# A change to a kernel

A Trainium2 kernel in raw Bass for eight cores. Each change is traced through the code before it is run; then its result is given, and at the end why.

## The inputs

From the reference program:

~~~python
D_MODEL = 1024
BATCH = 8
SEQ = 2048
DEPTH = 2
HEAD_DIM = 64
HEADS_PER_GROUP = 4
DILATION_PATTERNS = ((128, 1), (512, 4), (2048, 16))
N_DIL_GROUPS = len(DILATION_PATTERNS)
N_ATTN_HEADS = N_DIL_GROUPS * HEADS_PER_GROUP
ATTN_WIDTH = N_ATTN_HEADS * HEAD_DIM
ATTN_OUT_WIDTH = HEADS_PER_GROUP * HEAD_DIM
POOL_WINDOWS = (2, 4, 8, 16)
POOL_GROUP_WIDTH = 128
POOL_WIDTH = len(POOL_WINDOWS) * POOL_GROUP_WIDTH
N_BRANCHES = 2
IN_WIDTH = 3 * ATTN_WIDTH + POOL_WIDTH + N_BRANCHES * D_MODEL
N_BUCKETS = 32
MAX_DISTANCE = 1024
N_EXPERT_GROUPS = 8
EXPERTS_PER_GROUP = 8
N_EXPERTS = N_EXPERT_GROUPS * EXPERTS_PER_GROUP
TOP_K_IN_GROUP = 2
D_EXPERT = 512
MOE_BLOCK = 128
EPS = 1e-6
NEG_INF = -1e30
def setup_inputs(seed: int = 0) -> dict:
    key = jax.random.key(seed)
    ks = jax.random.split(key, 16)
    f32 = jnp.float32
    nrm = lambda k, shape, fan_in: jax.random.normal(k, shape, f32) * (fan_in ** -0.5)
    return {
        "x": jax.random.normal(ks[0], (BATCH, SEQ, D_MODEL), f32),
        "rel_bias": jax.random.normal(ks[1], (N_BUCKETS, N_ATTN_HEADS), f32) * 0.3,
        "norm_mix_g": 1.0 + 0.02 * jax.random.normal(ks[2], (DEPTH, D_MODEL), f32),
        "w_in": nrm(ks[3], (DEPTH, D_MODEL, IN_WIDTH), D_MODEL),
        "pool_w": nrm(ks[4], (DEPTH, len(POOL_WINDOWS), POOL_GROUP_WIDTH, POOL_GROUP_WIDTH), POOL_GROUP_WIDTH),
        "pool_scale": 1.0 + 0.1 * jax.random.normal(ks[5], (DEPTH, POOL_WIDTH), f32),
        "w_proj_attn": nrm(ks[6], (DEPTH, ATTN_OUT_WIDTH, D_MODEL), ATTN_OUT_WIDTH),
        "w_proj_pool": nrm(ks[7], (DEPTH, POOL_WIDTH, D_MODEL), POOL_WIDTH),
        "w_out": nrm(ks[8], (DEPTH, D_MODEL, D_MODEL), D_MODEL),
        "norm_ffn_g": 1.0 + 0.02 * jax.random.normal(ks[9], (DEPTH, D_MODEL), f32),
        "w_router_group": nrm(ks[10], (DEPTH, D_MODEL, N_EXPERT_GROUPS), D_MODEL),
        "w_router_expert": nrm(ks[11], (DEPTH, N_EXPERT_GROUPS, D_MODEL, EXPERTS_PER_GROUP), D_MODEL),
        "w_gate_e": nrm(ks[12], (DEPTH, N_EXPERTS, D_MODEL, D_EXPERT), D_MODEL),
        "w_up_e": nrm(ks[13], (DEPTH, N_EXPERTS, D_MODEL, D_EXPERT), D_MODEL),
        "w_down_e": nrm(ks[14], (DEPTH, N_EXPERTS, D_EXPERT, D_MODEL), D_EXPERT),
        "norm_final_g": 1.0 + 0.02 * jax.random.normal(ks[15], (D_MODEL,), f32),
    }
~~~

## The kernel

This version passes the check below. Parts that the changes do not touch are left out, as marked.

~~~python
import math
import numpy as np
import concourse.bass as bass
import concourse.mybir as mybir
from concourse.bass_utils import run_bass_kernel_spmd
F32 = mybir.dt.float32
BF16 = mybir.dt.bfloat16
I32 = mybir.dt.int32
ALU = mybir.AluOpType
AF = mybir.ActivationFunctionType
AX = mybir.AxisListType
S_ = 2048
D = 1024
NT = 16
# ... lines 15 to 26 stand in the diff
def tok_slice(dil, sub, blk):
    st = sub + dil * 128 * blk
# ... lines 29 to 41 left out
        for step in range(1, NATT + 1):
# ... lines 43 to 48 left out
def build():
# ... lines 50 to 56 left out
    w_out_d = dt("w_out", [2, D, D])
    wr_d = dt("wr", [2, D, 72])
    wg_d = dt("w_gate_e", [2, 64, D, 512])
    wu_d = dt("w_up_e", [2, 64, D, 512])
    wd_d = dt("w_down_e", [2, 64, 512, D])
    gvec_d = dt("gvec", [128, 5, D])
# ... lines 63 to 70 stand in the diff
        if name not in sems:
            sems[name] = nc.alloc_semaphore(name)
        return sems[name]
    base = (nc.sbuf_base + 63) // 64 * 64
    def at(name, shape, d, off):
        return nc.alloc_sbuf_tensor_at(name, shape, d, offset=base + off)
    h = at("h", [128, NT, D], F32, 0)
# ... lines 78 to 90 stand in the diff
    A0 = P0 + 49152
    wh = [at("wh%d" % i, [128, 8, 3, 128], BF16, A0 + 6144 * i) for i in range(2)]
    qA0 = [at("qA0_%d" % i, [128, S_], BF16, A0 + 12288 + 4096 * i) for i in range(2)]
    q0B = [at("q0B_%d" % i, [128, S_], BF16, A0 + 20480 + 4096 * i) for i in range(2)]
    kAB = [at("kAB%d" % i, [128, S_], BF16, A0 + 28672 + 4096 * i) for i in range(2)]
# ... lines 96 to 107 left out
    wpp = at("wpp", [128, 4, D], BF16, Q0 + 8192)
    wo = at("wo", [128, 8, D], BF16, Q0 + 16384)
    wgt = [at("wgt%d" % i, [128, 8, 2, 128], BF16, Q0 + 32768 + 4096 * i) for i in range(2)]
    g0 = at("g0", [128, 512], F32, Q0 + 40960)
    g1 = at("g1", [128, 512], F32, Q0 + 43008)
# ... lines 113 to 146 stand in the diff
    Tb = [Bx[i][:].bitcast(BF16).rearrange("p (c n) -> p c n", c=8) for i in range(2)]
    sc_banks = [B[2], B[3], Bx[0]]
    pv_banks = [B[4], B[5], Bx[1]]
    ident = cf[:, C_ID:C_ID + 128]
    tri = cf[:, C_TRI:C_TRI + 128]
    ones = cf[:, C_ONE:C_ONE + 128]
    sel65 = cf[:, C_SEL:C_SEL + 64]
    iota64 = cf[:, C_IOTA:C_IOTA + 64]
    xtk = lambda tt: xnT[:, tt // 2, (tt % 2) * 1024:(tt % 2) * 1024 + 1024]
    sA = lambda j: smA[:, j, :]
    bc = lambda ap2, n: ap2.unsqueeze(2).to_broadcast([128, NT, n])
    order = list(attn_order())
# ... lines 159 to 166 stand in the diff
    def phase_end(eng, me):
        phase_no[me] += 1
# ... lines 169 to 173 left out
        for tt in range(NT):
# ... lines 175 to 180 left out
    def pe_attn(e, l):
        n_pp = 0
        e.wait_ge(sem("attn_clear"), 7 * (l + 1))
        for kind, a, b in order:
# ... lines 185 to 211 left out
            else:
                hd, u = a, b
                _, sub, blk, kts = units[u]
# ... lines 215 to 253 left out
        for k, what in enumerate(POOL_ORDER):
# ... lines 255 to 268 left out
    def pe_gate(e, l):
        for nm in ("wpa", "wpp", "wo"):
            e.wait_ge(sem(nm), 16 * (l + 1))
        for tb in range(4):
            tsl = slice(tb * 512, (tb + 1) * 512)
            for dc in range(8):
                it = tb * 8 + dc
                G = l * 32 + it
# ... lines 277 to 295 left out
                if dc > 0:
                    e.wait_ge(sem("gate_s1"), G)
# ... lines 298 to 301 left out
            for i in range(8):
                ti, nh = i // 2, i % 2
# ... lines 304 to 317 left out
    def pe_router(e, l):
        e.wait_ge(sem("wr"), 16 * (l + 1))
        for tt in range(NT):
            e.wait_ge(sem("xf"), l * NT + tt + 1)
            for half in range(2):
                if tt >= 2:
                    e.wait_ge(sem("xfT_act" if half == 0 else "xfT_dve"), l * NT + tt - 1)
                bk = 2 + 2 * (tt % 2) + half
                for c4 in range(4):
                    c = half * 4 + c4
                    t = e.transpose(out=B[bk][:, c4 * 128:(c4 + 1) * 128], in_=xf2[tt % 2][:, c * 128:(c + 1) * 128],
                                    identity=ident)
                t.then_inc(sem("xf_tp"), 1)
            if tt > 0:
# ... lines 332 to 337 stand in the diff
                o = B[half][:, t8 * 64:(t8 + 1) * 64]
# ... lines 339 to 395 stand in the diff
        for l in range(2):
            pe_norm(e, l)
# ... lines 398 to 410 left out
    def act_stats(e, n):
        for tt in range(NT):
            if n == 0:
                e.wait_ge(sem("h_in%d" % tt), 16)
            if tt >= 2:
                e.wait_ge(sem("ssq"), n * NT + tt - 1)
            e.activation(out=junk[tt % 2][:], in_=h[:, tt, :], func=AF.Square,
                         accum_out=ssq[:, tt:tt + 1]).then_inc(sem("ssq"), 1)
        e.wait_ge(sem("var"), n + 1)
        e.activation(out=rstd[:], in_=rstd[:], func=AF.Sqrt).then_inc(sem("root"), 1)
    def act_norm(e, l):
        for tt in range(0, NT, 2):
            e.wait_ge(sem("xn_tp"), l * NT + tt + 1)
            e.copy(out=xnT[:, :, tt * 128:(tt + 1) * 128], in_=Tb[0]).then_inc(sem("xnT_act"), 1)
    def act_attn(e, l):
        e.wait_ge(sem("attn_clear"), 7 * (l + 1))
        n_pp = 0
        for kind, a, b in order:
            if kind == "proj":
# ... lines 430 to 432 left out
                if i < 4:
# ... lines 434 to 436 left out
                    e.activation(out=q0B[p % 2][64:128, tsl], in_=pp[64:128, :], func=AF.Copy,
                                 scale=0.125).then_inc(sem("q_out"), 1)
# ... lines 439 to 447 left out
    def act_denom(e, l):
        for i in range(16):
# ... lines 450 to 454 left out
            e.activation(out=rec[0:64, :], in_=rec[0:64, :], func=AF.Exp, scale=-1.0).then_inc(sem("rec"), 1)
    def act_pool(e, l):
        e.wait_ge(sem("u_clear"), 2 * (l + 1))
        e.wait_ge(sem("pscale"), 16)
        for k, what in enumerate(POOL_ORDER):
# ... lines 460 to 462 left out
            for tb in range(4):
# ... lines 464 to 466 left out
                else:
                    t = e.activation(out=mixedT[:, g, tb * 512:(tb + 1) * 512], in_=B[tb][:], func=AF.Copy,
                                     scale=pscale[:, l * 4 + g:l * 4 + g + 1])
                t.then_inc(sem("pool_out"), 1)
    def act_gate(e, l):
        for it in range(32):
            G = l * 32 + it
            e.wait_ge(sem("gate_g0"), G + 1)
            if it > 0:
                e.wait_ge(sem("gate_t1"), G)
            e.activation(out=g0[:], in_=B[2][:], func=AF.Sigmoid).then_inc(sem("gate_s0"), 1)
            e.wait_ge(sem("gate_g1"), G + 1)
            if it > 0:
                e.wait_ge(sem("gate_t2"), G)
            e.activation(out=g1[:], in_=B[3][:], func=AF.Sigmoid).then_inc(sem("gate_s1"), 1)
    def act_router(e, l):
        for tt in range(NT):
# ... lines 484 to 486 left out
            e.copy(out=xfT2[tt % 2][:, 0:4, :],
                   in_=B[2 + 2 * (tt % 2)][:].rearrange("p (a b) -> p a b", a=4)).then_inc(sem("xfT_act"), 1)
        e.wait_ge(sem("t8"), l + 1)
# ... lines 490 to 519 stand in the diff
            act_norm(e, l)
            phase_end(e, "act")
# ... lines 522 to 530 left out
            act_router(e, l)
            phase_end(e, "act")
# ... lines 533 to 538 stand in the diff
        return t.then_inc(sem("dve"), 1)
    def after_step(e):
        e.wait_ge(sem("dve"), steps[0])
    def dve_rstd(e, n):
        e.wait_ge(sem("ssq"), (n + 1) * NT)
        e.tensor_scalar(out=rstd[:], in0=ssq[:], scalar1=1.0 / D, scalar2=1e-6, op0=ALU.mult,
                        op1=ALU.add).then_inc(sem("var"), 1)
        e.wait_ge(sem("root"), n + 1)
        step(e.reciprocal(out=rstd[:], in_=rstd[:]))
        after_step(e)
        e.wait_ge(sem("gv"), 16 * (n + 1))
# ... lines 550 to 552 left out
    def dve_norm(e, l):
        for tt in range(NT):
# ... lines 555 to 557 left out
            if tt % 2 == 1:
                e.wait_ge(sem("xn_tp"), l * NT + tt + 1)
                e.tensor_copy(out=xnT[:, :, tt * 128:(tt + 1) * 128], in_=Tb[1]).then_inc(sem("xnT_dve"), 1)
    def dve_attn(e, l):
        e.wait_ge(sem("attn_clear"), 7 * (l + 1))
        n_pp = 0
        for kind, a, b in order:
# ... lines 565 to 577 left out
            else:
                hd, u = a, b
                _, sub, blk, kts = units[u]
# ... lines 581 to 614 left out
    def dve_gate(e, l):
        for tb in range(4):
            for dc in range(8):
                it = tb * 8 + dc
                G = l * 32 + it
                e.wait_ge(sem("gate_pa"), G + 1)
                e.wait_ge(sem("gate_s0"), G + 1)
                e.tensor_tensor(out=t1[:], in0=g0[:], in1=B[0][:], op=ALU.mult).then_inc(sem("gate_t1"), 1)
                e.wait_ge(sem("gate_pb"), G + 1)
                e.wait_ge(sem("gate_s1"), G + 1)
                e.tensor_tensor(out=t2[:], in0=g1[:], in1=B[1][:], op=ALU.mult).then_inc(sem("gate_t2"), 1)
                e.wait_ge(sem("gate_t2"), G + 1)
                if dc == 0 and tb > 0:
                    e.wait_ge(sem("wo_mm"), l * 32 + tb * 8)
                e.tensor_tensor(out=yT[:, dc, :], in0=t1[:], in1=t2[:], op=ALU.add).then_inc(sem("gate_y"), 1)
                e.wait_ge(sem("gate_y"), G + 1)
            for i in range(8):
                tt, nsl = tb * 4 + i // 2, slice(i % 2 * 512, (i % 2 + 1) * 512)
                e.wait_ge(sem("wo_mm"), l * 32 + tb * 8 + i + 1)
                e.tensor_tensor(out=h[:, tt, nsl], in0=h[:, tt, nsl], in1=B[i % 4][:], op=ALU.add).then_inc(sem("resid"), 1)
    def dve_logits(e, l, tt):
        e.wait_ge(sem("logit"), l * NT + tt + 1)
        e.tensor_copy(out=lgA[:, tt, :], in_=B[tt % 2][:, 0:72]).then_inc(sem("logit_out"), 1)
    def dve_router(e, l):
        T = NT
        for tt in range(NT):
            if tt >= 2:
                e.wait_ge(sem("xf_tp"), 2 * (l * NT + tt - 1))
                e.wait_ge(sem("xtok"), l * NT + tt - 1)
            dve_norm_tile(e, tt, xf2[tt % 2][:]).then_inc(sem("xf"), 1)
# ... lines 645 to 647 left out
            e.tensor_copy(out=xfT2[tt % 2][:, 4:8, :],
                          in_=B[3 + 2 * (tt % 2)][:].rearrange("p (a b) -> p a b", a=4)).then_inc(sem("xfT_dve"), 1)
            if tt > 0:
                dve_logits(e, l, tt - 1)
        dve_logits(e, l, NT - 1)
        e.wait_ge(sem("logit_out"), (l + 1) * NT)
        step(e.tensor_reduce(out=sA(0), in_=lgA[:, :, 0:8], axis=AX.X, op=ALU.max))
        after_step(e)
        step(e.tensor_tensor(out=ohgA[:], in0=lgA[:, :, 0:8], in1=bc(sA(0), 8), op=ALU.is_equal))
        e.tensor_tensor(out=t8A[:], in0=lgA[:, :, 0:8], in1=bc(sA(0), 8), op=ALU.subtract).then_inc(sem("t8"), 1)
        e.wait_ge(sem("t8_exp"), l + 1)
        step(e.tensor_reduce(out=sA(2), in_=t8A[:], axis=AX.X, op=ALU.add))
        after_step(e)
        step(e.reciprocal(out=sA(3), in_=sA(2)))
        step(e.tensor_scalar(out=t8A[:], in0=ohgA[:], scalar1=-1.0, scalar2=1e9, op0=ALU.add, op1=ALU.mult))
        after_step(e)
        step(e.tensor_tensor(out=emA[:].rearrange("p t (g e) -> p t g e", g=8),
                             in0=lgA[:, :, 8:72].rearrange("p t (g e) -> p t g e", g=8),
                             in1=t8A[:].unsqueeze(3).to_broadcast([128, T, 8, 8]), op=ALU.add))
        after_step(e)
        step(e.tensor_reduce(out=sA(4), in_=emA[:], axis=AX.X, op=ALU.max))
        after_step(e)
        step(e.tensor_tensor(out=oh1A[:], in0=emA[:], in1=bc(sA(4), 64), op=ALU.is_equal))
        after_step(e)
        step(e.scalar_tensor_tensor(out=em2A[:], in0=oh1A[:], scalar=-1e9, in1=emA[:], op0=ALU.mult, op1=ALU.add))
        after_step(e)
        step(e.tensor_reduce(out=sA(5), in_=em2A[:], axis=AX.X, op=ALU.max))
        after_step(e)
        step(e.tensor_tensor(out=oh2A[:], in0=em2A[:], in1=bc(sA(5), 64), op=ALU.is_equal))
        e.tensor_tensor(out=sA(6), in0=sA(5), in1=sA(4), op=ALU.subtract).then_inc(sem("gap"), 1)
        e.wait_ge(sem("gap_exp"), l + 1)
        step(e.tensor_scalar(out=sA(8), in0=sA(7), scalar1=1.0, scalar2=None, op0=ALU.add))
        after_step(e)
        step(e.reciprocal(out=sA(9), in_=sA(8)))
        after_step(e)
        step(e.tensor_tensor(out=sA(10), in0=sA(9), in1=sA(3), op=ALU.mult))
# ... lines 684 to 744 stand in the diff
        for l in range(2):
# ... lines 746 to 762 left out
        for tt in range(NT):
# ... lines 764 to 783 left out
    def pool_gate(e, l):
# ... lines 785 to 788 left out
        for it in range(32):
            dc = it % 8
            if it >= 2:
                e.wait_ge(sem("gate_g1"), l * 32 + it - 1)
# ... lines 793 to 849 stand in the diff
            pool_pool(e, l)
# ... lines 851 to 857 left out
    def sp_gv(e, n):
        e.dma_start(out=gv[:], in_=gvec_d[:, n, :]).then_inc(sem("gv"), 16)
    def sp_program(e):
        e.dma_start(out=cf[:], in_=cf_d).then_inc(sem("cf"), 16)
        e.dma_start(out=pscale[:], in_=pscale_d).then_inc(sem("pscale"), 16)
        for tt in range(NT):
            e.dma_start(out=h[:, tt, :], in_=x_d[tt * 128:(tt + 1) * 128, :]).then_inc(sem("h_in%d" % tt), 16)
        for l in range(2):
# ... lines 866 to 896 stand in the diff
            e.wait_ge(sem("ob"), tt + 1)
# ... lines 898 to 916 left out
def _host_consts(rel_bias):
    kk = np.arange(128)[:, None]
# ... lines 919 to 928 left out
    cf = np.zeros((128, C_N), np.float32)
# ... lines 930 to 933 left out
    for g, w in enumerate(POOLW):
        e = np.ones(16, np.float32)
        for i in range(8):
            cnt = min(i + w - w // 2, S_) - max(i - w // 2, 0)
            e[i] = w / cnt
            ii = S_ - 8 + i
            cnt = min(ii + w - w // 2, S_) - max(ii - w // 2, 0)
# ... lines 941 to 946 stand in the diff
           w_router_group, w_router_expert, w_gate_e, w_up_e, w_down_e, norm_final_g, _cores=8):
    f = lambda a: np.ascontiguousarray(np.asarray(a, dtype=np.float32))
    x = f(x)
    rel_bias = f(rel_bias)
    biasT, cf = _host_consts(rel_bias)
    gvec = np.stack([f(norm_mix_g)[0], f(norm_ffn_g)[0], f(norm_mix_g)[1], f(norm_ffn_g)[1], f(norm_final_g)], 0)
    gvec = np.ascontiguousarray(np.broadcast_to(gvec[None], (128, 5, D)))
    pscale = np.ascontiguousarray(f(pool_scale).reshape(2, 4, 128).transpose(2, 0, 1).reshape(128, 8))
    wre = f(w_router_expert).transpose(0, 2, 1, 3).reshape(2, D, 64)
    wr = np.ascontiguousarray(np.concatenate([f(w_router_group), wre], axis=2))
# ... lines 957 to 971 left out
~~~

## The check

Each version is built for the chip and then run in the instruction-level simulator with its race detector on. The run must end, and the outputs must be finite and agree with the reference within bounds. A version can fail by a data race, a semaphore race, a deadlock, NaN or inf, wrong values, a read of memory that it has not written, or a refusal by the build. The simulator fills memory that was never written with NaN and refuses most reads of bytes that still belong to an earlier tile.

## Change 1, to the kernel above

~~~diff
--- before.py
+++ after.py
@@ -15,12 +15,15 @@
 INW = 4864
 CAPG = 384
 CAPE = 128
+NOV = 31
+NCOL = 96
 NEGM = -30000.0
 GROUPS = ((1, 0), (4, 1), (16, 2))
 POOLW = (2, 4, 8, 16)
 C_ID, C_TRI, C_ONE, C_IOTA, C_EDGE, C_SEL = 0, 128, 256, 384, 768, 832
-C_N = 896
-NSLOT, NPRE = 8, 4
+C_ID2, C_P2, C_I2K = 896, 928, 929
+C_N = 993
+NSLOT, NPRE = 9, 4
 NPROJ, NATT = 24, 32
 def bias_index(h, ty):
     return h * 3 + ty if h < 8 else 24 + (h - 8)
@@ -63,8 +66,8 @@
     pscale_d = dt("pscale", [128, 8])
     bias_d = dt("biasT", [128, 28, 128])
     cf_d = dt("cf32", [128, C_N])
-    xg_d = dt("xg_scr", [64 * CAPE, D], BF16, kind="Internal")
-    yg_d = dt("yg_scr", [64 * CAPE, D], BF16, kind="Internal")
+    xt_d = dt("xt_scr", [S_, D], BF16, kind="Internal")
+    y2_d = dt("y2_scr", [2 * S_, D], BF16, kind="Internal")
     out_d = dt("out", [S_, D], kind="ExternalOutput")
     sems = {}
     def sem(name):
@@ -78,13 +81,13 @@
     xnT = at("xnT", [128, 8, S_], BF16, 65536)
     biasT = at("biasT_s", [128, 28, 128], BF16, 98304)
     cf = at("cf", [128, C_N], F32, 105472)
-    gv = at("gv", [128, D], F32, 109056)
-    pscale = at("pscale_s", [128, 8], F32, 113152)
-    identb = at("identb", [128, 128], BF16, 113216)
-    ssq = at("ssq", [128, NT], F32, 113472)
-    rstd = at("rstd", [128, NT], F32, 113536)
-    P0 = 115712
-    junk = [at("junk0", [128, D], BF16, 113600), at("junk1", [128, D], BF16, P0 + 95040)]
+    gv = at("gv", [128, D], F32, 109504)
+    pscale = at("pscale_s", [128, 8], F32, 113600)
+    identb = at("identb", [128, 128], BF16, 113664)
+    ssq = at("ssq", [128, NT], F32, 113920)
+    rstd = at("rstd", [128, NT], F32, 113984)
+    P0 = 116096
+    junk = [at("junk0", [128, D], BF16, 114048), at("junk1", [128, D], BF16, P0 + 94656)]
     xnb = [at("xnb%d" % i, [128, D], BF16, P0 + 2048 * i) for i in range(2)]
     oT = at("oT", [128, 4, S_], BF16, P0)
     accO = at("accO", [128, 4, S_], F32, P0 + 16384)
@@ -113,34 +116,58 @@
     t1 = at("t1", [128, 512], F32, Q0 + 45056)
     t2 = at("t2", [128, 512], F32, Q0 + 47104)
     yT = at("yT", [128, 8, 512], BF16, Q0 + 49152)
-    desti = at("desti", [128, NT, 2], I32, P0)
-    cwt = at("cwt", [128, NT, 2], F32, P0 + 128)
-    wslot = [at("ws%d" % i, [128, 4096], BF16, P0 + 256 + 8192 * i) for i in range(NSLOT)]
-    R0 = P0 + 256 + 8192 * NPRE
-    destf = at("destf", [128, NT, 2], F32, R0)
-    wr = at("wr_s", [128, 8, 72], F32, R0 + 128)
-    xf2 = [at("xf%d" % i, [128, D], F32, R0 + 2432 + 4096 * i) for i in range(2)]
-    xfT2 = [at("xfT%d" % i, [128, 8, 128], F32, R0 + 10624 + 4096 * i) for i in range(2)]
-    lgA = at("lgA", [128, NT, 72], F32, R0 + 18816)
-    ohgA = at("ohgA", [128, NT, 8], F32, R0 + 23424)
-    t8A = at("t8A", [128, NT, 8], F32, R0 + 23936)
-    R1 = R0 + 24448
-    emA = at("emA", [128, NT, 64], F32, R1)
-    em2A = at("em2A", [128, NT, 64], F32, R1 + 4096)
-    oh1A = at("oh1A", [128, NT, 64], F32, R1 + 8192)
-    oh2A = at("oh2A", [128, NT, 64], F32, R1 + 12288)
-    ohEA = at("ohEA", [128, NT, 64], F32, R1 + 16384)
-    t64A = at("t64A", [128, NT, 64], F32, R1 + 20480)
-    csA = at("csA", [128, NT, 64], F32, R1 + 24576)
-    rankA = at("rankA", [128, NT, 64], F32, R1 + 28672)
-    smA = at("smA", [128, 16, NT], F32, R1 + 32768)
-    E0 = P0 + 256 + 8192 * NSLOT
-    xe = [at("xe%d" % i, [128, D], BF16, E0 + 2048 * i) for i in range(2)]
-    xeT = [at("xeT%d" % i, [128, 8, 128], BF16, E0 + 4096 + 2048 * i) for i in range(2)]
-    sil = [at("sil%d" % i, [128, 512], F32, E0 + 8192 + 2048 * i) for i in range(2)]
-    hw = [at("hw%d" % i, [128, 512], BF16, E0 + 12288 + 1024 * i) for i in range(2)]
-    ye = [at("ye%d" % i, [128, D], BF16, E0 + 14336 + 2048 * i) for i in range(2)]
-    gy = [at("gy%d" % i, [128, D], BF16, E0 + 18432 + 2048 * i) for i in range(3)]
+    xix = at("xix", [128, NCOL], I32, P0)
+    yix = at("yix", [128, NCOL], I32, P0 + 384)
+    cws = at("cws", [128, NCOL], F32, P0 + 768)
+    wix = at("wix", [128, 32], I32, P0 + 1152)
+    wslot = [at("ws%d" % i, [128, 4096], BF16, P0 + 1536 + 8192 * i if i < 8 else 65536) for i in range(NSLOT)]
+    wov = [at("wov%d" % i, [128, 4096], BF16, 73728 + 8192 * i) for i in range(3)]
+    XE0 = P0 + 1536 + 8192 * NPRE
+    R0 = XE0 + 8192
+    wr = at("wr_s", [128, 8, 72], F32, R0)
+    XF0 = R0 + 2304
+    xf2 = [at("xf%d" % i, [128, D], F32, XF0 + 4096 * i) for i in range(2)]
+    xfT2 = [at("xfT%d" % i, [128, 8, 128], F32, XF0 + 8192 + 4096 * i) for i in range(2)]
+    emA = at("emA", [128, NT, 64], F32, XF0)
+    em2A = at("em2A", [128, NT, 64], F32, XF0 + 4096)
+    t64A = at("t64A", [128, NT, 64], F32, XF0 + 8192)
+    csA = at("csA", [128, NT, 64], F32, XF0 + 12288)
+    ohr = [at("ohr%d" % k, [128, NT, 128], F32, XF0 + 8192 * k) for k in range(2)]
+    lgA = at("lgA", [128, NT, 72], F32, XF0 + 16384)
+    ohgA = at("ohgA", [128, NT, 8], F32, XF0 + 20992)
+    t8A = at("t8A", [128, NT, 8], F32, XF0 + 21504)
+    R1 = XF0 + 22016
+    oh1A = at("oh1A", [128, NT, 64], F32, R1)
+    oh2A = at("oh2A", [128, NT, 64], F32, R1 + 4096)
+    ohEA = at("ohEA", [128, NT, 64], F32, R1 + 8192)
+    val = [at("val%d" % k, [128, NT, 2, NCOL], F32, R1 + 12288 * k) for k in range(2)]
+    ovc = at("ovc", [128, 32, 64], F32, R1 + 12288)
+    R2 = R1 + 24576
+    smA = at("smA", [128, 12, NT], F32, R2)
+    code = at("code", [128, 2, NT], F32, R2 + 768)
+    codei = at("codei", [128, 2 * NT], I32, R2 + 896)
+    ri = at("ri", [128, 2 * NT], I32, R2 + 1024)
+    qi = at("qi", [128, 2 * NT], I32, R2 + 1152)
+    ei = at("ei", [128, 2 * NT], I32, R2 + 1280)
+    oi = at("oi", [128, 2 * NT], I32, R2 + 1408)
+    rf = at("rf", [128, 2 * NT], F32, R2 + 1536)
+    colf = at("colf", [128, 2 * NT], F32, R2 + 1664)
+    tmp32 = [at("tmp32_%d" % i, [128, 32], F32, R2 + 1792 + 128 * i) for i in range(3)]
+    cnti = at("cnti", [128, 64], I32, R2 + 2176)
+    nov = at("nov", [128, 64], F32, R2 + 2432)
+    ovend = at("ovend", [128, 64], F32, R2 + 2688)
+    tab = at("tab", [128, 64], F32, R2 + 2944)
+    zero64 = at("zero64", [128, 64], F32, R2 + 3200)
+    t96 = at("t96", [128, NCOL], F32, R2 + 3456)
+    y96 = at("y96", [128, NCOL], F32, R2 + 3840)
+    assert R2 + 4224 <= 212800
+    xe = [at("xe%d" % i, [128, D], BF16, XE0 + 2048 * i) for i in range(4)]
+    E0 = P0 + 1536 + 8192 * 8
+    xeT = [at("xeT%d" % i, [128, 8, 128], BF16, E0 + 2048 * i) for i in range(2)]
+    sil = [at("sil%d" % i, [128, 512], F32, E0 + 4096 + 2048 * i) for i in range(2)]
+    hw = [at("hw%d" % i, [128, 512], BF16, E0 + 8192 + 1024 * i) for i in range(2)]
+    ye = [at("ye%d" % i, [128, D], BF16, E0 + 10240 + 2048 * i) for i in range(3)]
+    yt = [at("yt%d" % i, [128, 2, D], BF16, 73728 + 4096 * i) for i in range(4)]
     ob = [at("ob%d" % i, [128, D], F32, P0 + 4096 * i) for i in range(2)]
     B = [nc.alloc_psum_tensor("ps_B%d" % i, [128, 512], F32) for i in range(6)]
     Bx = [nc.alloc_psum_tensor("ps_Bx%d" % i, [128, 512], F32) for i in range(2)]
@@ -159,8 +186,20 @@
     units = [(hd,) + u for hd in range(12) for u in attn_units(hd)]
     def wview(m):
         return wslot[m % NSLOT][:].rearrange("p (c n) -> p c n", c=4 if m % 3 == 2 else 8)
+    blocks = []
+    for ex_ in range(64):
+        blocks.append(("main", ex_, ex_))
+        if ex_ % 2 == 1 and ex_ // 2 < NOV:
+            blocks.append(("over", ex_ // 2, 64 + ex_ // 2))
+    NBLK = len(blocks)
+    place = {b[2]: i for i, b in enumerate(blocks)}
+    def block_weight(i, j):
+        kind, n, _ = blocks[i]
+        if kind == "main":
+            return wview(3 * n + j)
+        return wov[j][:].rearrange("p (c n) -> p c n", c=4 if j == 2 else 8)
     def w_loaded(l, m):
-        per = [len(range(s, 192, NSLOT)) for s in range(NSLOT)]
+        per = [len(range(s_, 192, NSLOT)) for s_ in range(NSLOT)]
         return 16 * (l * per[m % NSLOT] + m // NSLOT + 1)
     ENGINES = ("pe", "act", "dve", "pool", "sp")
     phase_no = {e: 0 for e in ENGINES}
@@ -332,6 +371,8 @@
                 pe_logits(e, l, tt - 1)
         pe_logits(e, l, NT - 1)
         e.wait_ge(sem("onehots"), l + 1)
+        e.matmul(out=B[2][:, 0:64], lhsT=ones, rhs=csA[:, NT - 1, :], start=True, stop=False)
+        e.matmul(out=B[2][:, 0:64], lhsT=ones, rhs=ohEA[:, NT - 1, :], start=False, stop=True).then_inc(sem("count_mm"), 1)
         for half in range(2):
             for t8 in range(8):
                 tt = half * 8 + t8
@@ -339,57 +380,69 @@
                 e.matmul(out=o, lhsT=tri, rhs=ohEA[:, tt, :], start=True, stop=False)
                 t = e.matmul(out=o, lhsT=ones, rhs=csA[:, tt, :], start=False, stop=True)
             t.then_inc(sem("rank_mm"), 1)
+        for i in range(32):
+            e.wait_ge(sem("val"), l * 32 + i + 1)
+            t = e.matmul(out=B[3][:, 0:2 * NCOL], lhsT=ohr[i // NT][:, i % NT, :],
+                         rhs=val[i // NT][:, i % NT, :, :].rearrange("p a b -> p (a b)"), start=(i == 0), stop=(i == 31))
+        t.then_inc(sem("slots_mm"), 1)
     def bank(i):
         return B[i % 6]
-    def pe_expert_b(e, l, ex):
-        X = l * 64 + ex
-        n = dn_bank(ex)
+    def up_bank(i):
+        return 0 if i == 0 else 4 * i - 2
+    def dn_bank(i):
+        return 4 * i + 4 if i < NBLK - 1 else 4 * i + 2
+    bank_use = {}
+    for i_ in range(NBLK):
+        bank_use[up_bank(i_)] = ("sil", i_)
+        bank_use[up_bank(i_) + 1] = ("hw", i_)
+        bank_use[dn_bank(i_)] = ("ye0", i_)
+        bank_use[dn_bank(i_) + 1] = ("ye1", i_)
+    def wait_bank(e, l, n):
+        if n >= 6:
+            what, i = bank_use[n - 6]
+            e.wait_ge(sem(what), l * NBLK + i + 1)
+    def wait_weight(e, l, i, j):
+        kind, n, _ = blocks[i]
+        if kind == "main":
+            e.wait_ge(sem("ws%d" % ((3 * n + j) % NSLOT)), w_loaded(l, 3 * n + j))
+        else:
+            e.wait_ge(sem("wov%d" % j), 16 * (l * NOV + n + 1))
+    def pe_down(e, l, i):
+        X = l * NBLK + i
+        n = dn_bank(i)
+        w = block_weight(i, 2)
         e.wait_ge(sem("hw"), X + 1)
-        e.wait_ge(sem("ws%d" % ((3 * ex + 2) % NSLOT)), w_loaded(l, 3 * ex + 2))
+        wait_weight(e, l, i, 2)
         for nh in range(2):
             wait_bank(e, l, n + nh)
             for fc in range(4):
-                t = e.matmul(out=bank(n + nh)[:], lhsT=hw[ex % 2][:, fc * 128:(fc + 1) * 128],
-                             rhs=wview(3 * ex + 2)[:, fc, nh * 512:(nh + 1) * 512], start=(fc == 0), stop=(fc == 3))
+                t = e.matmul(out=bank(n + nh)[:], lhsT=hw[i % 2][:, fc * 128:(fc + 1) * 128],
+                             rhs=w[:, fc, nh * 512:(nh + 1) * 512], start=(fc == 0), stop=(fc == 3))
             t.then_inc(sem("down%d" % nh), 1)
-    def up_bank(ex):
-        return 0 if ex == 0 else 4 * ex - 2
-    def dn_bank(ex):
-        return 4 * ex + 4 if ex < 63 else 4 * 63 + 2
-    bank_use = {}
-    for ex_ in range(64):
-        bank_use[up_bank(ex_)] = ("sil", ex_)
-        bank_use[up_bank(ex_) + 1] = ("hw", ex_)
-        bank_use[dn_bank(ex_)] = ("ye0", ex_)
-        bank_use[dn_bank(ex_) + 1] = ("ye1", ex_)
-    def wait_bank(e, l, n):
-        if n >= 6:
-            what, ex = bank_use[n - 6]
-            e.wait_ge(sem(what), l * 64 + ex + 1)
     def pe_experts(e, l):
-        for ex in range(64):
-            k = ex % 2
-            X = l * 64 + ex
-            e.wait_ge(sem("xe%d" % k), 16 * (l * 32 + ex // 2 + 1))
-            if ex >= 2:
+        for i in range(NBLK):
+            k = i % 2
+            X = l * NBLK + i
+            e.wait_ge(sem("xe%d" % (i % 4)), 16 * (l * len(range(i % 4, NBLK, 4)) + i // 4 + 1))
+            if i >= 2:
                 e.wait_ge(sem("xeT"), X - 1)
             for c in range(8):
-                t = e.transpose(out=Tb[k][:, c, :], in_=xe[k][:, c * 128:(c + 1) * 128], identity=identb[:])
+                t = e.transpose(out=Tb[k][:, c, :], in_=xe[i % 4][:].rearrange("p (q c) -> p c q", c=8)[:, c, :], identity=identb[:])
             t.then_inc(sem("xe_tp"), 1)
             e.wait_ge(sem("xeT"), X + 1)
             for j in range(2):
-                m = 3 * ex + j
-                n = up_bank(ex) + j
+                n = up_bank(i) + j
+                w = block_weight(i, j).rearrange("p c (q f) -> p c f q", f=4)
                 wait_bank(e, l, n)
-                e.wait_ge(sem("ws%d" % (m % NSLOT)), w_loaded(l, m))
+                wait_weight(e, l, i, j)
                 for fc in range(4):
                     for c in range(8):
-                        t = e.matmul(out=bank(n)[:, fc * 128:(fc + 1) * 128], lhsT=wview(m)[:, c, fc * 128:(fc + 1) * 128],
+                        t = e.matmul(out=bank(n)[:, fc * 128:(fc + 1) * 128], lhsT=w[:, c, fc, :],
                                      rhs=xeT[k][:, c, :], start=(c == 0), stop=(c == 7))
                 t.then_inc(sem("gate_mm" if j == 0 else "up_mm"), 1)
-            if ex > 0:
-                pe_expert_b(e, l, ex - 1)
-        pe_expert_b(e, l, 63)
+            if i > 0:
+                pe_down(e, l, i - 1)
+        pe_down(e, l, NBLK - 1)
     def pe_program(e):
         e.wait_ge(sem("identb"), 1)
         e.wait_ge(sem("biasT"), 16)
@@ -490,30 +543,26 @@
         e.activation(out=t8A[:], in_=t8A[:], func=AF.Exp).then_inc(sem("t8_exp"), 1)
         e.wait_ge(sem("gap"), l + 1)
         e.activation(out=sA(7), in_=sA(6), func=AF.Exp).then_inc(sem("gap_exp"), 1)
-        for half in range(2):
-            e.wait_ge(sem("rank_mm"), l * 2 + half + 1)
-            e.copy(out=rankA[:, half * 8:(half + 1) * 8, :],
-                   in_=B[half][:].rearrange("p (a c) -> p a c", c=64)).then_inc(sem("rank"), 1)
     def act_experts(e, l):
-        for ex in range(65):
-            if ex < 64:
-                X = l * 64 + ex
-                k = ex % 2
+        for i in range(NBLK + 1):
+            if i < NBLK:
+                X = l * NBLK + i
+                k = i % 2
                 e.wait_ge(sem("xe_tp"), X + 1)
-                if ex >= 2:
+                if i >= 2:
                     e.wait_ge(sem("up_mm"), X - 1)
                 e.copy(out=xeT[k][:], in_=Tb[k]).then_inc(sem("xeT"), 1)
                 e.wait_ge(sem("gate_mm"), X + 1)
-                if ex >= 2:
+                if i >= 2:
                     e.wait_ge(sem("hw"), X - 1)
-                e.activation(out=sil[k][:], in_=bank(up_bank(ex))[:], func=AF.Silu).then_inc(sem("sil"), 1)
-            if ex > 0:
-                X = l * 64 + ex - 1
-                k = (ex - 1) % 2
+                e.activation(out=sil[k][:], in_=bank(up_bank(i))[:], func=AF.Silu).then_inc(sem("sil"), 1)
+            if i > 0:
+                X = l * NBLK + i - 1
+                c = blocks[i - 1][2]
                 e.wait_ge(sem("down0"), X + 1)
-                if ex >= 3:
-                    e.wait_ge(sem("yg%d" % k), 16 * (l * 32 + (ex - 1) // 2))
-                e.copy(out=ye[k][:, 0:512], in_=bank(dn_bank(ex - 1))[:]).then_inc(sem("ye0"), 1)
+                wait_ye(e, l, i - 1)
+                e.activation(out=ye[(i - 1) % 3][:, 0:512], in_=bank(dn_bank(i - 1))[:], func=AF.Copy,
+                             scale=cws[:, c:c + 1]).then_inc(sem("ye0"), 1)
     def act_program(e):
         for l in range(2):
             act_stats(e, 2 * l)
@@ -533,6 +582,9 @@
             act_experts(e, l)
             phase_end(e, "act")
         act_stats(e, 4)
+    def wait_ye(e, l, i):
+        if i >= 3:
+            e.wait_ge(sem("ys%d" % (i % 3)), 16 * (l * len(range(i % 3, NBLK, 3)) + i // 3))
     steps = [0]
     def step(t):
         steps[0] += 1
@@ -684,61 +736,104 @@
         after_step(e)
         step(e.tensor_tensor(out=sA(11), in0=sA(10), in1=sA(7), op=ALU.mult))
         step(e.tensor_tensor(out=ohEA[:], in0=oh1A[:], in1=oh2A[:], op=ALU.add))
-        e.wait_ge(sem("cs_clear"), l + 1)
+        step(e.memset(csA[:, 0, :], 0.0))
         for tt in range(1, NT):
             after_step(e)
             step(e.tensor_tensor(out=csA[:, tt, :], in0=csA[:, tt - 1, :], in1=ohEA[:, tt - 1, :], op=ALU.add))
         after_step(e)
-        e.tensor_copy(out=t64A[:, 0, 0:1], in_=csA[:, 15, 0:1]).then_inc(sem("onehots"), 1)
+        e.memset(zero64[:], 0.0).then_inc(sem("onehots"), 1)
         e.wait_ge(sem("onehots"), l + 1)
-        e.wait_ge(sem("rank"), 2 * (l + 1))
+        e.wait_ge(sem("count_mm"), l + 1)
+        step(e.tensor_scalar(out=cnti[:], in0=B[2][:, 0:64], scalar1=127.0, scalar2=None, op0=ALU.add))
+        after_step(e)
+        step(e.tensor_scalar(out=cnti[:], in0=cnti[:], scalar1=7, scalar2=None, op0=ALU.logical_shift_right))
+        after_step(e)
+        step(e.tensor_scalar(out=nov[:], in0=cnti[:], scalar1=-1.0, scalar2=0.0, op0=ALU.add, op1=ALU.max))
+        after_step(e)
+        step(e.tensor_tensor_scan(out=ovend[:], data0=nov[:], data1=zero64[:], initial=0.0, op0=ALU.add, op1=ALU.add))
+        after_step(e)
+        step(e.tensor_tensor(out=tab[:], in0=ovend[:], in1=nov[:], op=ALU.subtract))
+        after_step(e)
+        step(e.scalar_tensor_tensor(out=tab[:], in0=tab[:], scalar=131072.0, in1=cf[:, C_I2K:C_I2K + 64], op0=ALU.mult, op1=ALU.add))
+        after_step(e)
+        for half in range(2):
+            e.wait_ge(sem("rank_mm"), l * 2 + half + 1)
+            step(e.tensor_tensor(out=emA[:, half * 8:(half + 1) * 8, :], in0=B[half][:].rearrange("p (a c) -> p a c", c=64),
+                                 in1=tab[:].unsqueeze(1).to_broadcast([128, 8, 64]), op=ALU.add))
+        after_step(e)
         for k, ohk in ((0, oh1A), (1, oh2A)):
-            step(e.tensor_tensor(out=t64A[:], in0=ohk[:], in1=rankA[:], op=ALU.mult))
+            step(e.tensor_tensor(out=t64A[:], in0=ohk[:], in1=emA[:], op=ALU.mult))
             after_step(e)
-            step(e.tensor_reduce(out=sA(12 + k), in_=t64A[:], axis=AX.X, op=ALU.add))
+            step(e.tensor_reduce(out=code[:, k, :], in_=t64A[:], axis=AX.X, op=ALU.add))
             after_step(e)
-            step(e.tensor_tensor(out=t64A[:], in0=ohk[:], in1=iota64.unsqueeze(1).to_broadcast([128, T, 64]), op=ALU.mult))
-            after_step(e)
-            step(e.tensor_reduce(out=sA(14 + k), in_=t64A[:], axis=AX.X, op=ALU.add))
-            after_step(e)
-            step(e.scalar_tensor_tensor(out=destf[:, :, k], in0=sA(14 + k), scalar=float(CAPE), in1=sA(12 + k),
-                                        op0=ALU.mult, op1=ALU.add))
-            step(e.tensor_scalar(out=sA(1), in0=sA(12 + k), scalar1=float(CAPE), scalar2=1e6, op0=ALU.is_ge, op1=ALU.mult))
-            after_step(e)
-            step(e.tensor_tensor(out=destf[:, :, k], in0=destf[:, :, k], in1=sA(1), op=ALU.add))
-            after_step(e)
-            step(e.tensor_scalar(out=sA(1), in0=sA(12 + k), scalar1=float(CAPE), scalar2=None, op0=ALU.is_lt))
-            after_step(e)
-            step(e.tensor_tensor(out=cwt[:, :, k], in0=sA(10 + k), in1=sA(1), op=ALU.mult))
-            after_step(e)
-        e.tensor_copy(out=desti[:], in_=destf[:]).then_inc(sem("desti"), 1)
-    def dve_expert_b(e, l, ex):
-        X = l * 64 + ex
-        k = ex % 2
+        step(e.tensor_copy(out=codei[:], in_=code[:].rearrange("p a b -> p (a b)")))
+        after_step(e)
+        step(e.tensor_scalar(out=ri[:], in0=codei[:], scalar1=127, scalar2=None, op0=ALU.bitwise_and))
+        step(e.tensor_scalar(out=qi[:], in0=codei[:], scalar1=7, scalar2=15, op0=ALU.logical_shift_right, op1=ALU.bitwise_and))
+        step(e.tensor_scalar(out=ei[:], in0=codei[:], scalar1=11, scalar2=63, op0=ALU.logical_shift_right, op1=ALU.bitwise_and))
+        step(e.tensor_scalar(out=oi[:], in0=codei[:], scalar1=17, scalar2=None, op0=ALU.logical_shift_right))
+        after_step(e)
+        step(e.tensor_copy(out=rf[:], in_=ri[:]))
+        step(e.tensor_tensor(out=tmp32[0][:], in0=oi[:], in1=qi[:], op=ALU.add))
+        after_step(e)
+        step(e.scalar_tensor_tensor(out=tmp32[1][:], in0=tmp32[0][:], scalar=63.0, in1=ei[:], op0=ALU.add, op1=ALU.subtract))
+        after_step(e)
+        step(e.scalar_tensor_tensor(out=tmp32[2][:], in0=qi[:], scalar=0.0, in1=tmp32[1][:], op0=ALU.is_gt, op1=ALU.mult))
+        after_step(e)
+        step(e.tensor_tensor(out=colf[:], in0=tmp32[2][:], in1=ei[:], op=ALU.add))
+        after_step(e)
+        for i in range(32):
+            k, tt = i // NT, i % NT
+            iot = cf[:, C_IOTA:C_IOTA + 128]
+            e.tensor_scalar(out=ohr[k][:, tt, :], in0=iot, scalar1=rf[:, i:i + 1], scalar2=None, op0=ALU.is_equal)
+            e.tensor_scalar(out=val[k][:, tt, 0, :], in0=iot[:, 0:NCOL], scalar1=colf[:, i:i + 1],
+                            scalar2=cf[:, C_ID2 + i:C_ID2 + i + 1], op0=ALU.is_equal, op1=ALU.mult)
+            e.tensor_scalar(out=val[k][:, tt, 1, :], in0=iot[:, 0:NCOL], scalar1=colf[:, i:i + 1],
+                            scalar2=sA(10 + k)[:, tt:tt + 1], op0=ALU.is_equal, op1=ALU.mult).then_inc(sem("val"), 1)
+        e.wait_ge(sem("slots_mm"), l + 1)
+        step(e.tensor_scalar(out=t96[:], in0=B[3][:, 0:NCOL], scalar1=0.0, scalar2=1.0e6, op0=ALU.is_equal, op1=ALU.mult))
+        step(e.tensor_copy(out=cws[:], in_=B[3][:, NCOL:2 * NCOL]))
+        after_step(e)
+        step(e.scalar_tensor_tensor(out=yix[:], in0=B[3][:, 0:NCOL], scalar=-1.0, in1=t96[:], op0=ALU.add, op1=ALU.add))
+        after_step(e)
+        e.tensor_scalar(out=xix[:], in0=yix[:], scalar1=1, scalar2=None, op0=ALU.logical_shift_right).then_inc(sem("slots"), 1)
+        e.wait_ge(sem("slots"), l + 1)
+        step(e.tensor_tensor(out=ovc[:], in0=ovend[:].unsqueeze(1).to_broadcast([128, 32, 64]),
+                             in1=cf[:, C_IOTA:C_IOTA + 32].unsqueeze(2).to_broadcast([128, 32, 64]), op=ALU.is_le))
+        after_step(e)
+        step(e.tensor_reduce(out=tmp32[0][:], in_=ovc[:], axis=AX.X, op=ALU.add))
+        after_step(e)
+        step(e.tensor_scalar(out=tmp32[1][:], in0=tmp32[0][:], scalar1=63.5, scalar2=1.0e6, op0=ALU.is_gt, op1=ALU.mult))
+        after_step(e)
+        step(e.scalar_tensor_tensor(out=tmp32[2][:], in0=tmp32[0][:], scalar=128.0, in1=tmp32[1][:], op0=ALU.mult, op1=ALU.add))
+        after_step(e)
+        e.tensor_scalar(out=wix[:], in0=tmp32[2][:], scalar1=cf[:, C_P2:C_P2 + 1], scalar2=float(l * 8192),
+                        op0=ALU.add, op1=ALU.add).then_inc(sem("wix"), 1)
+    def dve_down(e, l, i):
+        X = l * NBLK + i
+        c = blocks[i][2]
         e.wait_ge(sem("down1"), X + 1)
-        if ex >= 2:
-            e.wait_ge(sem("yg%d" % k), 16 * (l * 32 + ex // 2))
-        e.tensor_copy(out=ye[k][:, 512:1024], in_=bank(dn_bank(ex) + 1)[:]).then_inc(sem("ye1"), 1)
+        wait_ye(e, l, i)
+        e.tensor_scalar(out=ye[i % 3][:, 512:1024], in0=bank(dn_bank(i) + 1)[:], scalar1=cws[:, c:c + 1], scalar2=None,
+                        op0=ALU.mult).then_inc(sem("ye1"), 1)
     def dve_experts(e, l):
-        for ex in range(64):
-            X = l * 64 + ex
-            k = ex % 2
+        for i in range(NBLK):
+            X = l * NBLK + i
+            k = i % 2
             e.wait_ge(sem("sil"), X + 1)
             e.wait_ge(sem("up_mm"), X + 1)
-            if ex >= 2:
+            if i >= 2:
                 e.wait_ge(sem("down1"), X - 1)
-            e.tensor_tensor(out=hw[k][:], in0=sil[k][:], in1=bank(up_bank(ex) + 1)[:], op=ALU.mult).then_inc(sem("hw"), 1)
-            if ex > 0:
-                dve_expert_b(e, l, ex - 1)
-        dve_expert_b(e, l, 63)
-        for i in range(32):
-            tt, k = i // 2, i % 2
-            G = l * 32 + i
-            e.wait_ge(sem("gy%d" % (i % 3)), 16 * (l * len(range(i % 3, 32, 3)) + i // 3 + 1))
-            if k == 1:
-                e.wait_ge(sem("comb"), G)
-            e.scalar_tensor_tensor(out=h[:, tt, :], in0=gy[i % 3][:], scalar=cwt[:, tt, k:k + 1], in1=h[:, tt, :],
-                                   op0=ALU.mult, op1=ALU.add).then_inc(sem("comb"), 1)
+            e.tensor_tensor(out=hw[k][:], in0=sil[k][:], in1=bank(up_bank(i) + 1)[:], op=ALU.mult).then_inc(sem("hw"), 1)
+            if i > 0:
+                dve_down(e, l, i - 1)
+        dve_down(e, l, NBLK - 1)
+        for tt in range(NT):
+            G = l * 2 * NT + 2 * tt
+            e.wait_ge(sem("yt%d" % (tt % 4)), 16 * (l * 4 + tt // 4 + 1))
+            e.tensor_tensor(out=h[:, tt, :], in0=h[:, tt, :], in1=yt[tt % 4][:, 0, :], op=ALU.add).then_inc(sem("comb"), 1)
+            e.wait_ge(sem("comb"), G + 1)
+            e.tensor_tensor(out=h[:, tt, :], in0=h[:, tt, :], in1=yt[tt % 4][:, 1, :], op=ALU.add).then_inc(sem("comb"), 1)
     def dve_program(e):
         e.wait_ge(sem("cf"), 16)
         e.tensor_copy(out=identb[:], in_=ident).then_inc(sem("identb"), 1)
@@ -793,57 +888,78 @@
             for t_ in range(2):
                 e.dma_start(out=wgt[it % 2][:, :, t_, :], in_=wgates[:, :, t_, dc * 128:(dc + 1) * 128]).then_inc(sem("wgt%d" % (it % 2)), 16)
     def pool_weight(e, l, m):
-        src = (wg_d, wu_d, wd_d)[m % 3][l, m // 3].rearrange("(c p) n -> p c n", p=128)
+        src = (wg_d, wu_d, wd_d)[m % 3][l, m // 3].rearrange("(p c) n -> p c n", p=128)
         e.dma_start(out=wview(m), in_=src).then_inc(sem("ws%d" % (m % NSLOT)), 16)
     def pool_router(e, l):
         for m in range(NPRE):
             pool_weight(e, l, m)
-        e.memset(csA[:, 0, :], 0.0).then_inc(sem("cs_clear"), 1)
+        for i in range(4):
+            e.memset(xe[i][:], 0.0).then_inc(sem("xe_clear"), 1)
         for tt in range(NT):
             e.wait_ge(sem("xf"), l * NT + tt + 1)
             e.tensor_copy(out=xtk(tt), in_=xf2[tt % 2][:]).then_inc(sem("xtok"), 1)
-        e.wait_ge(sem("desti"), l + 1)
-    bc_reg = nc.gpsimd.alloc_register("bc_reg")
+        e.wait_ge(sem("xe_clear"), 4 * (l + 1))
+        e.wait_ge(sem("slots"), l + 1)
+    xt_bound = nc.gpsimd.alloc_register("xt_bound")
+    y2_bound = nc.gpsimd.alloc_register("y2_bound")
+    w_bound = nc.gpsimd.alloc_register("w_bound")
+    def pool_rows(e, l, i):
+        c = blocks[i][2]
+        if i >= 4:
+            e.wait_ge(sem("xe_tp"), l * NBLK + i - 3)
+        e.indirect_dma_start(out=xe[i % 4][:], out_offset=None, in_=xt_d,
+                             in_offset=bass.IndirectOffsetOnAxis(ap=xix[:, c:c + 1], axis=0),
+                             bounds_check=xt_bound, oob_is_err=False).then_inc(sem("xe%d" % (i % 4)), 16)
+    def pool_over_weights(e, l, j):
+        if j > 0:
+            e.wait_ge(sem("down1"), l * NBLK + place[64 + j - 1] + 1)
+        for n, w_d in enumerate((wg_d, wu_d, wd_d)):
+            rows = w_d.rearrange("l e (p c) n -> (l e p) (c n)", p=128)
+            e.indirect_dma_start(out=wov[n][:], out_offset=None, in_=rows,
+                                 in_offset=bass.IndirectOffsetOnAxis(ap=wix[:, j:j + 1], axis=0),
+                                 bounds_check=w_bound, oob_is_err=False).then_inc(sem("wov%d" % n), 16)
+    def pool_store(e, l, i):
+        c = blocks[i][2]
+        e.wait_ge(sem("ye0"), l * NBLK + i + 1)
+        e.wait_ge(sem("ye1"), l * NBLK + i + 1)
+        e.indirect_dma_start(out=y2_d, out_offset=bass.IndirectOffsetOnAxis(ap=yix[:, c:c + 1], axis=0),
+                             in_=ye[i % 3][:], in_offset=None, bounds_check=y2_bound,
+                             oob_is_err=False).then_inc(sem("ys%d" % (i % 3)), 16)
     def pool_experts(e, l):
-        e.wait_ge(sem("xtok"), (l + 1) * NT)
-        e.wait_ge(sem("xg_init"), 16 * 64)
-        for i in range(32):
-            tt, k = i // 2, i % 2
-            if i >= 8:
-                e.wait_ge(sem("xgs%d" % (i % 8)), 16 * (l * 4 + i // 8))
-            e.indirect_dma_start(out=xg_d, out_offset=bass.IndirectOffsetOnAxis(ap=desti[:, tt, k:k + 1], axis=0),
-                                 in_=xtk(tt), in_offset=None, bounds_check=bc_reg,
-                                 oob_is_err=False).then_inc(sem("xgs%d" % (i % 8)), 16)
+        for i in range(3):
+            pool_rows(e, l, i)
         for m in range(NPRE, NSLOT):
             pool_weight(e, l, m)
         for i in range(3):
-            e.memset(gy[i][:], 0.0).then_inc(sem("gy_clear"), 1)
-        for ex in range(65):
-            if ex < 64:
+            e.memset(wov[i][:], 0.0).then_inc(sem("wov_clear"), 1)
+        e.wait_ge(sem("wix"), l + 1)
+        e.wait_ge(sem("wov_clear"), 3 * (l + 1))
+        pool_over_weights(e, l, 0)
+        for i in range(NBLK + 2):
+            if i + 3 < NBLK:
+                pool_rows(e, l, i + 3)
+            if i < NBLK and blocks[i][0] == "main":
                 for j in range(2):
-                    if 3 * ex + j + NSLOT < 192:
-                        e.wait_ge(sem("gate_mm" if j == 0 else "up_mm"), l * 64 + ex + 1)
-                        pool_weight(e, l, 3 * ex + j + NSLOT)
-            if ex > 0 and 3 * ex - 1 + NSLOT < 192:
-                e.wait_ge(sem("down1"), l * 64 + ex)
-                pool_weight(e, l, 3 * ex - 1 + NSLOT)
-        e.wait_ge(sem("gy_clear"), 3 * (l + 1))
-        e.wait_ge(sem("yg0"), 16 * 32 * (l + 1))
-        e.wait_ge(sem("yg1"), 16 * 32 * (l + 1))
-        for i in range(32):
-            tt, k = i // 2, i % 2
-            if i >= 3:
-                e.wait_ge(sem("comb"), l * 32 + i - 2)
-            e.indirect_dma_start(out=gy[i % 3][:, :], out_offset=None, in_=yg_d,
-                                 in_offset=bass.IndirectOffsetOnAxis(ap=desti[:, tt, k:k + 1], axis=0),
-                                 bounds_check=bc_reg, oob_is_err=False).then_inc(sem("gy%d" % (i % 3)), 16)
+                    m = 3 * blocks[i][1] + j + NSLOT
+                    if m < 192:
+                        e.wait_ge(sem("gate_mm" if j == 0 else "up_mm"), l * NBLK + i + 1)
+                        pool_weight(e, l, m)
+            if 0 < i <= NBLK:
+                kind, n, _ = blocks[i - 1]
+                if kind == "main" and 3 * n + 2 + NSLOT < 192:
+                    e.wait_ge(sem("down1"), l * NBLK + i)
+                    pool_weight(e, l, 3 * n + 2 + NSLOT)
+                if kind == "over" and n + 1 < NOV:
+                    pool_over_weights(e, l, n + 1)
+            if i >= 2:
+                pool_store(e, l, i - 2)
     def pool_program(e):
-        e.reg_mov(bc_reg, 64 * CAPE - 1)
+        e.reg_mov(xt_bound, S_ - 1)
+        e.reg_mov(y2_bound, 2 * S_ - 1)
+        e.reg_mov(w_bound, 2 * 64 * 128 - 1)
         e.dma_start(out=biasT[:], in_=bias_d).then_inc(sem("biasT"), 16)
         for l in range(2):
             phase_end(e, "pool")
-            if l == 0:
-                e.memset(junk[0][:], 0.0).then_inc(sem("junk_clear"), 1)
             pool_attn(e, l)
             phase_end(e, "pool")
             phase_end(e, "pool")
@@ -866,31 +982,24 @@
             sp_gv(e, 2 * l)
             e.wait_ge(sem("gv"), 16 * (2 * l + 1))
             phase_end(e, "sp")
-            if l == 0:
-                e.wait_ge(sem("junk_clear"), 1)
-                for a_ in range(64):
-                    e.dma_start(out=xg_d[a_ * 128:(a_ + 1) * 128, :], in_=junk[0][:]).then_inc(sem("xg_init"), 16)
-                e.wait_ge(sem("xg_init"), 16 * 64)
             phase_end(e, "sp")
             phase_end(e, "sp")
             phase_end(e, "sp")
             phase_end(e, "sp")
             sp_gv(e, 2 * l + 1)
             e.dma_start(out=wr[:], in_=wr_d[l].rearrange("(c p) n -> p c n", p=128)).then_inc(sem("wr"), 16)
+            for tt in range(NT):
+                e.wait_ge(sem("xtok"), l * NT + tt + 1)
+                e.dma_start(out=xt_d[tt * 128:(tt + 1) * 128, :], in_=xtk(tt)).then_inc(sem("xt%d" % (tt % 3)), 16)
+            for i in range(3):
+                e.wait_ge(sem("xt%d" % i), 16 * (l + 1) * len(range(i, NT, 3)))
             phase_end(e, "sp")
-            for i in range(8):
-                e.wait_ge(sem("xgs%d" % i), 16 * 4 * (l + 1))
-            for ex in range(65):
-                if ex < 64:
-                    k = ex % 2
-                    if ex >= 2:
-                        e.wait_ge(sem("xe_tp"), l * 64 + ex - 1)
-                    e.dma_start(out=xe[k][:], in_=xg_d[ex * CAPE:(ex + 1) * CAPE, :]).then_inc(sem("xe%d" % k), 16)
-                if ex > 0:
-                    k = (ex - 1) % 2
-                    e.wait_ge(sem("ye0"), l * 64 + ex)
-                    e.wait_ge(sem("ye1"), l * 64 + ex)
-                    e.dma_start(out=yg_d[(ex - 1) * CAPE:ex * CAPE, :], in_=ye[k][:]).then_inc(sem("yg%d" % k), 16)
+            for i in range(3):
+                e.wait_ge(sem("ys%d" % i), 16 * (l + 1) * len(range(i, NBLK, 3)))
+            for tt in range(NT):
+                if tt >= 4:
+                    e.wait_ge(sem("comb"), l * 2 * NT + 2 * (tt - 3))
+                e.dma_start(out=yt[tt % 4][:], in_=y2_d[tt * 256:(tt + 1) * 256, :].rearrange("(p k) n -> p k n", k=2)).then_inc(sem("yt%d" % (tt % 4)), 16)
             phase_end(e, "sp")
         sp_gv(e, 4)
         for tt in range(NT):
@@ -941,6 +1050,10 @@
             e[8 + i] = w / cnt
         cf[:, C_EDGE + g * 16:C_EDGE + g * 16 + 16] = e[None, :]
     cf[64, C_SEL:C_SEL + 64] = 1.0
+    i = np.arange(32)[None, :]
+    cf[:, C_ID2:C_ID2 + 32] = 2 * (i % NT * 128 + kk) + i // NT + 1
+    cf[:, C_P2] = np.arange(128)
+    cf[:, C_I2K:C_I2K + 64] = 2048 * np.arange(64)[None, :]
     return biasT, cf
 _NC_CACHE = {}
 def kernel(x, rel_bias, norm_mix_g, w_in, pool_w, pool_scale, w_proj_attn, w_proj_pool, w_out, norm_ffn_g,
~~~

### Trace

1. Hunks in diff order.
- Constants: `NOV = 31`, `NCOL = 96`, `C_N = 993`, `NSLOT, NPRE = 9, 4`.
- DRAM scratch: `xg_d`, `yg_d` become `xt_d` [2048, 1024] and `y2_d` [4096, 1024].
- MoE SBUF map: `xix`, `yix`, `cws`, `wix`, nine `wslot`, three `wov`, four `xe`, router scratch, three `ye`, four `yt`.
- Block list: 64 main + 31 overflow, `NBLK` 95.
- PE router: `count_mm` into `B[2]`, 32 accumulating matmuls into `B[3]`; PE experts run over blocks.
- ACT: `rank` copies removed; expert output scaled by `cws`.
- DVE: `cs_clear` wait replaced by a memset; slot tables built from `emA`, `val`, `ohr`; combine from `yt`.
- Pool: `xe` memsets, row gathers, overflow weights, scatter stores.
- SP: `xg_init` removed; `xt_d` stores and `y2_d` loads added.
- Host: `C_ID2`, `C_P2`, `C_I2K` filled.

2. Constants and `cf`. 993 × 4 = 3972 bytes from 105472 ends at 109444, below `gv` at 109504. `C_I2K` 929 + 64 = 993, and `C_ID2` 896 + 32 = 928. These close. `_host_consts` writes all three before upload.

3. Space. XE0 = 116096 + 1536 + 32768 = 150400. R0 = 158592, XF0 = 160896, R1 = 182912, R2 = 207488. R2 + 4224 = 211712, within the assert's 212800. `junk1` is 210752 + 2048 = 212800. The total fits the old bound: the former `junk1` ended at 115712 + 95040 + 2048 = 212800 too.

4. Weight slots against `xe`. `wslot[i]` starts at `P0 + 1536 + 8192 * i if i < 8`, so slot 4 covers 117632 + 32768 = 150400 to 158592. `xe` is placed at `XE0 + 2048 * i` for four buffers, which covers 150400 to 158592. Does slot 4 really get used beside `xe`? `NSLOT` is 9 and only m = 0..3 are loaded in `pool_router`. `pool_experts` then runs `for i in range(3): pool_rows(e, l, i)`, followed at once by `for m in range(NPRE, NSLOT): pool_weight(e, l, m)`. The first trip, m = 4, writes all 8192 bytes of slot 4.

5. Order between those writes. `pool_rows(0)` has no wait, since its `if i >= 4` is false, and increments `xe0`. `pool_weight(4)` has no wait at all and increments `ws4`. Both DMAs write 150400..152448. The Trainium skill's DMA page states that two DMAs through the same engine or queue are not ordered and that the completion semaphore is the ordering available. No wait on `xe0`, `xe1` or `xe2` stands between them. Two unordered writes to the same SBUF bytes follow.

6. The reader side. PE at block 0 waits `xe0` ≥ 16 and transposes `xe[0]`, without a wait on `ws4`. So the `ws4` write is also unordered against that read. Later, `pool_rows(3)` writes `xe[3]` over the same slot while the up or down weights of expert 1 (m = 4 is 3·1+1) sit there. This is certain, not dependent on routed data, at layer 0.

7. Router scratch, an earlier phase. `xf2[0]` is XF0..XF0+4096, and `emA` is the same range; `em2A` equals `xf2[1]`. The old map kept them apart: `xf2` ended at R0 + 10624 and `emA` began at R0 + 24448. Who reads `xf2` last? PE transposes and Pool's `e.tensor_copy(out=xtk(tt), in_=xf2[tt % 2][:])`, which increments `xtok`.

8. DVE waits on `xtok` only at `if tt >= 2`: `e.wait_ge(sem("xtok"), l * NT + tt - 1)`. At tt = 2 that is 1; at tt = 15 it is 14, so the copies of tokens 0..13 are finished. Copies 14 (from `xf2[0]`) and 15 (from `xf2[1]`) have no DVE wait in the printed lines. After the logits DVE waits `logit_out`, its own steps, and `t8_exp` from ACT, then writes `emA`. None of these comes from Pool. Could a chain carry Pool's completion? `xf_tp`, `logit`, `xfT_act` and `t8` come from PE, ACT and DVE; nothing printed makes them wait for `xtok` 15 or 16. Three lines of the loop are left out, but they stand ahead of the `xfT2` copy of each trip. The old layout needed no wait there. The old `cs_clear` wait was a Pool increment issued before the copies, and it is gone as well. So Pool's read of `xf2[0]` and DVE's write of `emA` have no order on the printed lines.

9. The other overlays. `t64A` and `csA` lie on `xfT2`; their readers are the logits matmuls, and all `logit` increments are waited on before `logit_out` reaches 16. `ohr[0]` lies on `emA` and `em2A`, whose last DVE reads are closed by `after_step`. `ohr[1]` lies on `t64A` and `csA`: PE's reads of `csA` are closed by `rank_mm` 2. `val[0]` lies on `oh1A`, `oh2A`, `ohEA`: 12288 bytes, read by PE before `rank_mm`. `ovc` lies on `val[1]` and is written after `slots_mm`. These close.

10. PSUM. `count_mm` writes `B[2]` after `onehots`, by which time all `logit_out` are in. `slots_mm` writes 192 fp32 columns of `B[3]`, under 512, in one group with start only at i = 0. In `B[2]` one group of two runs. Rank groups in `B[0]` and `B[1]` start and finish one after another. The bank arithmetic matches the old pattern with `NBLK` = 95: `up_bank(94)` = 374 and `dn_bank(94)` = 378, so no bank number is skipped. This holds.

11. Operands. `yix` has at most one PSUM tensor input with `t96` in SBUF, legal by the skill's PSUM page. Shifts use int32 tiles. Codes reach at most about 31·131072 + 63·2048 + 2047, roughly 4.2 million, below 2^24, so the fp32 values are exact. Unfilled slots give -1 + 1e6, and xix 499999 is past 2047: the gather skips the row, and `xe` was memset once. `xe_clear` counts 4(l + 1), matched by the wait.

12. Counts. `xe` waits: residue 0 of 95 in 4 has 24 uses, and PE waits 16·(24·l + i//4 + 1), consistent. `ys` uses 32, 32, 31 per layer, consistent in `wait_ye` and SP. `yt` 4 per layer and `comb` 2 per tile agree: at tt = 4 SP waits `comb` ≥ 2. `wov` has 31 per layer; j = 0 follows `wov_clear` and `wix`. No cycle is visible: `pool_store(i - 2)` needs blocks whose rows were issued earlier.

13. `wslot[8]` and `wov` lie in the `xnT` range. SP waits all `xt0..2` before its `phase_end`, which bounds the `xtk` readers, although the body of `phase_end` is left out. `yt` on `wov[0]` and `wov[1]` is written after every `ys` completes, so the last overflow block is done.

14. Two faults stand, both unordered accesses to the same SBUF. The `emA`/`xf2` overlay is met first, in layer 0's router, and rests on missing waits. The exact overlap of `wslot[4]` with `xe[0..3]` follows in the expert phase and is certain. Values would also be damaged by it, but the race detector is on and the unordered accesses come before any output comparison. The forecast is a data race.

Verdict before the run: it fails with a data race (chance of passing: 3 in 100).

### Result

The version failed with a data race.

~~~text
RaceCondition: Single-core race (core 0)
WRITE(emA_111) without proper synchronization with prior op READ(xf0_107) which is Pool instruction #124, but this WRITE is only synchronized with Pool instructions through #123.
Prior Instruction I-36028 :  PL TensorCopy out=[dt.bfloat16@xnT_44_set+14336:[[16384, 128], [1, 1024]]] in=[dt.float32@xf0_107_set:[[1024, 128], [1, 1024]]]  update:S[xtok]++1
Current Instruction I-32625 : DVE TensorTensor out=[dt.float32@emA_111_set:[[1024, 128], [1, 1024]]] in=[dt.float32@lgA_117_set+8:[[1152, 128], [72, 16], [1, 64]], dt.float32@t8A_119_set:[[128, 128], [1, 128], [0, 8]]] op=AluOpType.add  update:S[dve]++1
~~~

## Trying a fix

Step 8 found this: Pool instruction #124 is the xf0_107 copy for tile 14, while DVE's write of emA_111 is ordered only through #123. DVE needs all 16 `xtok` counts, which also cover `em2A`. Steps 4 to 6 name the second slip, `wslot[4]` over `xe`.

~~~diff
--- before.py
+++ after.py
@@ -121,5 +121,6 @@
     cws = at("cws", [128, NCOL], F32, P0 + 768)
     wix = at("wix", [128, 32], I32, P0 + 1152)
-    wslot = [at("ws%d" % i, [128, 4096], BF16, P0 + 1536 + 8192 * i if i < 8 else 65536) for i in range(NSLOT)]
+    wslot = [at("ws%d" % i, [128, 4096], BF16, P0 + 1536 + 8192 * (i if i < NPRE else i + 1) if i < 8 else 65536)
+             for i in range(NSLOT)]
     wov = [at("wov%d" % i, [128, 4096], BF16, 73728 + 8192 * i) for i in range(3)]
     XE0 = P0 + 1536 + 8192 * NPRE
@@ -163,5 +164,5 @@
     assert R2 + 4224 <= 212800
     xe = [at("xe%d" % i, [128, D], BF16, XE0 + 2048 * i) for i in range(4)]
-    E0 = P0 + 1536 + 8192 * 8
+    E0 = P0 + 1536 + 8192 * 9
     xeT = [at("xeT%d" % i, [128, 8, 128], BF16, E0 + 2048 * i) for i in range(2)]
     sil = [at("sil%d" % i, [128, 512], F32, E0 + 4096 + 2048 * i) for i in range(2)]
@@ -714,4 +715,5 @@
         step(e.tensor_scalar(out=t8A[:], in0=ohgA[:], scalar1=-1.0, scalar2=1e9, op0=ALU.add, op1=ALU.mult))
         after_step(e)
+        e.wait_ge(sem("xtok"), (l + 1) * NT)
         step(e.tensor_tensor(out=emA[:].rearrange("p t (g e) -> p t g e", g=8),
                              in0=lgA[:, :, 8:72].rearrange("p t (g e) -> p t g e", g=8),
~~~

The wait covers both `xf2` readers, and Pool's copies need only `xf`, so no cycle forms. Slots 4 to 7 move to 158592..191360, clear of `xe`; the expert tiles then end at 207744, below `junk1` at 210752. `xeT[1]` now touches the range of `ovc`, which the partly unprinted `phase_end` likely separates. The remaining risk is a fault hidden so far in the indirect transfers or the left-out lines. Chance of passing: 80 in 100.

The patched version passed the check.

The run confirms the wait and the moved slots together, not apart; the patched version was not run on a chip. "both `xf2` readers" is loose: PE's transposes also read `xf2`. The `phase_end` remark guessed at left-out lines; Besides `xeT[1]`, both `sil`, both `hw` and `ye[0]` lie in the range of `ovc`, and `ye[2]` now also meets `smA`. The same barrier covers all of these.

## Why change 1 failed

A write over a buffer that another engine reads must be ordered after that engine's last read, by a direct wait or by a chain of waits. The detector applies this rule; the old layout needed no such order, because it kept `xf2` and `emA` apart.

The Trainium skill's overview calls unsynchronised concurrent access by engines a real hazard, so a chip could overwrite `xf2[0]` before it is copied out. Timing may hide it (not run).

The trace in hindsight. The forecast was right, and by the reported cause: step 8 decided it.

Three small false steps. Step 9 says that `oh1A`, `oh2A` and `ohEA` are read by PE before `rank_mm`; PE's printed matmuls read only `ohEA`, while the other two are read by DVE and closed by `after_step`, so its conclusion stands. Step 6 says "the up or down weights of expert 1" sit in the slot. m = 4 is 3·1 + 1, the up weight only; m = 5 goes to slot 5. Step 11 says that `xe` was memset once, but `pool_router` clears all four buffers in each layer, which is why `xe_clear` counts 4(l + 1).

Step 8 rested partly on left-out lines of `dve_router`, step 9 on the left-out `pe_logits`, and step 13 on the left-out `phase_end`; the result settles step 8.

The second fault, `wslot[4]` on `xe`, was real in the code, but the failing run stopped earlier and never reported it. The patched version lacks it: slot 4 starts at 158592, where `xe` ends, and `E0` moves by the same 8192 bytes.

To carry over. When a change lays new scratch over a buffer that another engine still reads, check that the new writer is ordered after that engine's last read, directly or through a chain: a two-buffer loop's wait two trips back does not by itself cover the final two reads.
